# A change to a kernel

A Trainium2 kernel in raw Bass. Each change is traced through the code before it is run; then its result is given, and at the end why.

## The inputs

From the reference program:

~~~python
D_MODEL = 2048
BATCH = 1
SEQ = 256
DEPTH = 2
EPS = 1e-5
ROPE_THETA = 500000.0
BLOCK = 128
NEG_INF = -1e30
SWA_WINDOW = 128
A_Q_HEADS = 16
A_KV_HEADS = 4
A_HEAD_DIM = 64
A_Q_COLS = A_Q_HEADS * A_HEAD_DIM
A_KV_COLS = A_KV_HEADS * A_HEAD_DIM
B_WIDTH = 1024
CONV_WIDTH = 3
IN0_SPLITS = [A_Q_COLS, A_Q_COLS + A_KV_COLS, A_Q_COLS + 2 * A_KV_COLS,
              A_Q_COLS + 2 * A_KV_COLS + B_WIDTH, A_Q_COLS + 2 * A_KV_COLS + 2 * B_WIDTH]
IN0_COLS = A_Q_COLS + 2 * A_KV_COLS + 3 * B_WIDTH
MIX0_WIDTH = A_Q_COLS + B_WIDTH
C_Q_RANK = 512
C_HEADS = 16
C_HEAD_DIM = 128
IDX_HEADS = 16
IDX_HEAD_DIM = 64
INDEX_TOPK = 256
IN1_SPLITS = [C_Q_RANK, C_Q_RANK + C_HEAD_DIM, C_Q_RANK + 2 * C_HEAD_DIM,
              C_Q_RANK + 2 * C_HEAD_DIM + IDX_HEAD_DIM]
IN1_COLS = C_Q_RANK + 2 * C_HEAD_DIM + IDX_HEAD_DIM + IDX_HEADS
UQ_COLS = C_HEADS * C_HEAD_DIM + IDX_HEADS * IDX_HEAD_DIM
MIX1_WIDTH = C_HEADS * C_HEAD_DIM
PEER_HEADS = 8
PEER_N_KEYS = 128
def setup_inputs(seed: int = 0) -> dict:
    key = jax.random.key(seed)
    ks = jax.random.split(key, 24)
    f32 = jnp.float32
    def nrm(k, shape, scale):
        return jax.random.normal(k, shape, f32) * scale
    def gain(k, n):
        return 1.0 + 0.02 * jax.random.normal(k, (n,), f32)
    return {
        'x': jax.random.normal(ks[0], (BATCH, SEQ, D_MODEL), f32),
        'positions': jnp.broadcast_to(jnp.arange(SEQ, dtype=jnp.int32), (BATCH, SEQ)),
        'norm_mix0': gain(ks[1], D_MODEL),
        'w_in0': nrm(ks[2], (D_MODEL, IN0_COLS), D_MODEL ** -0.5),
        'sinks0': nrm(ks[3], (A_Q_HEADS,), 0.5),
        'conv_w0': nrm(ks[4], (CONV_WIDTH, B_WIDTH), CONV_WIDTH ** -0.5),
        'w_out0': nrm(ks[5], (MIX0_WIDTH, D_MODEL), MIX0_WIDTH ** -0.5),
        'norm_ffn0': gain(ks[6], D_MODEL),
        'peer_wq0': nrm(ks[7], (D_MODEL, PEER_HEADS * PEER_QDIM), D_MODEL ** -0.5),
        'peer_keys0': nrm(ks[8], (PEER_HEADS, 2, PEER_N_KEYS, PEER_HALF), PEER_HALF ** -0.5),
        'peer_u0': nrm(ks[9], (PEER_EXPERTS, D_MODEL), D_MODEL ** -0.5),
        'peer_v0': nrm(ks[10], (PEER_EXPERTS, D_MODEL), 0.25),
        'norm_mix1': gain(ks[11], D_MODEL),
        'w_in1': nrm(ks[12], (D_MODEL, IN1_COLS), D_MODEL ** -0.5),
        'g_qa1': gain(ks[13], C_Q_RANK),
        'w_uq1': nrm(ks[14], (C_Q_RANK, UQ_COLS), C_Q_RANK ** -0.5),
        'w_out1': nrm(ks[15], (MIX1_WIDTH, D_MODEL), MIX1_WIDTH ** -0.5),
        'norm_ffn1': gain(ks[16], D_MODEL),
        'peer_wq1': nrm(ks[17], (D_MODEL, PEER_HEADS * PEER_QDIM), D_MODEL ** -0.5),
        'peer_keys1': nrm(ks[18], (PEER_HEADS, 2, PEER_N_KEYS, PEER_HALF), PEER_HALF ** -0.5),
        'peer_u1': nrm(ks[19], (PEER_EXPERTS, D_MODEL), D_MODEL ** -0.5),
        'peer_v1': nrm(ks[20], (PEER_EXPERTS, D_MODEL), 0.25),
        'norm_final': gain(ks[21], D_MODEL),
    }
def setup_inputs(seed=0):
    import zlib
    import numpy as np
    out = dict(_drawn_inputs(seed))
    spreads = {}
    factors = {'sinks0': 3.546, 'g_qa1': 2.877, 'norm_ffn1': 3.737, 'norm_final': 2.76}
    for name, (base, spread) in spreads.items():
        noise = np.random.default_rng([zlib.crc32(name.encode()), seed]).standard_normal(out[name].shape)
        drawn = base * np.exp(spread * noise) if base else spread * noise
        out[name] = __import__('jax').numpy.asarray(drawn.astype(out[name].dtype))
    for name, factor in factors.items():
        out[name] = (out[name] * factor).astype(out[name].dtype)
    return out
~~~

## The kernel

This version passes the check below. Parts that the changes do not touch are left out, as marked.

~~~python
from contextlib import ExitStack
import numpy as np
import concourse.bass as bass
from concourse import mybir
P = 128
D = 2048
T = 256
NB = T // P
KT_ = D // P
CH = 512
EPS = 1e-5
NEG = -1e30
# ... lines 13 to 20 left out
PEER_H = 8
PEER_K = 16
NKEY = 128
SLOTS = PEER_H * PEER_K
# ... lines 25 to 31 stand in the diff
    for name, *row in (("in1", 8, 1, 2, 0), ("uq", 6, 2, 6, 0), ("out1", 16, 1, 0, 1), ("wq1", 16, 1, 4, 0))]
CONV_ORDER = (2, 3, 4, 5, 0, 1)
HALVES = 2 * len(CONV_ORDER)
CONV_BESIDE = [(2, 3), (4, 5), (6,), (7,), (8,), (9,), (10,), (11,)]
NORMS = [(0, (0, 1)), (1, (0,)), (1, (1,)), (2, (0,)), (3, (0,)), (2, (1,)), (3, (1,)),
         (4, (0,)), (4, (1,))]
SHARED = {1: 4, 3: 24, 5: 24}
DVE_COLS = 1024
# ... lines 40 to 54 left out
def added_after(name, b=0):
    return added_before(name, b) + next(row[5] for row in LARGE + SMALL if row[:2] == (name, b))
def gains_loaded(n):
    return 1 + sum(NORMS[i][0] != NORMS[i - 1][0] for i in range(1, n + 1))
# ... lines 59 to 62 left out
def program(nc, x, positions, norm_mix0, w_in0, sinks0, conv_w0, w_out0, norm_ffn0, peer_wq0,
            peer_keys0, peer_u0, peer_v0, norm_mix1, w_in1, g_qa1, w_uq1, w_out1, norm_ffn1,
            peer_wq1, peer_keys1, peer_u1, peer_v1, norm_final, out):
# ... lines 66 to 73 left out
    with ctx:
        def sb(name, shape, dt=fp32):
            return ctx.enter_context(nc.sbuf_tensor(name, shape, dt))
        def sem(name):
            return ctx.enter_context(nc.semaphore(name))
        X = sb("X", [P, NB, D])
        H = sb("H", [P, NB, D])
        HT = sb("HT", [P, KT_, T])
        MT = sb("MT", [P, KT_, T])
        PR = sb("PR", [P, 9216])
        A = sb("A", [P, 4096])
# ... lines 85 to 90 stand in the diff
        band = sb("band", [P, T])
        keep = sb("keep", [P, T])
        VB = sb("VB", [P, NB, P])
        ikdup = sb("ikdup", [P, P])
        iota16 = sb("iota16", [P, PEER_K])
        sinks_in = sb("sinks_in", [P, HEADS])
        sinks = sb("sinks", [P, HEADS])
        conv_w = sb("conv_w", [P, 3, 8])
        pos_i = sb("pos_i", [P, NB], i32)
        pos_f = sb("pos_f", [P, NB])
        halves = pos_f
        cosT = sb("cosT", [P, NB, HALF_ROT])
        sinT = sb("sinT", [P, NB, HALF_ROT])
        ang = sb("ang", [P, NB, HALF_ROT])
        turns = sb("turns", [P, NB, HALF_ROT])
        stat = sb("stat", [P, 8, NB])
        soft = sb("soft", [P, 2, 6, 4])
        iw = sb("iw", [P, NB, HEADS])
        score = sb("score", [P, T])
        max8 = sb("max8", [P, 8])
        gsum = sb("gsum", [P, 2, PEER_H])
        gate = sb("gate", [P, NB, SLOTS])
        eidx = sb("eidx", [P, NB, SLOTS], u32)
        dots16 = sb("dots16", [P, PEER_K])
        dots = sb("dots", [P, SLOTS])
        wgt = sb("wgt", [P, SLOTS])
        ps = ctx.enter_context(nc.psum_tensor("ps", [P, 8 * 512], fp32))
        def flat(t):
            return t[:, :, :].rearrange("p a b -> p (a b)")
        Hf, MTf = flat(H), flat(MT)
        QKV = PR[:, 0:3072].rearrange("p (b n) -> p b n", b=NB)
        GATES = PR[:, 3072:9216].rearrange("p (g t) -> p g t", t=T)
        PKT0 = PR[:, 4096:6144].rearrange("p (g n) -> p g n", n=NKEY)
# ... lines 124 to 136 stand in the diff
        QT0 = Hf[:, 2048:4096].rearrange("p (k t) -> p k t", t=T)
        rope_tmp0 = Hf[:, 0:2048].rearrange("p (k n) -> p k n", k=4)
        rope_tmp1 = MTf[:, 1024:2048].rearrange("p (k n) -> p k n", k=4)
        SC = [[A[:, 0:1024], A[:, 1024:2048]], [A[:, 0:1024]] * 2]
        PT = [[A[:, 2048:3072], A[:, 3072:4096]], [A[:, 1024:2048]] * 2]
        SC, PT = ([[t.rearrange("p (h k) -> p h k", h=4) for t in pair] for pair in both] for both in (SC, PT))
        IXL = [t.rearrange("p (h k) -> p h k", h=4) for t in (A[:, 0:1024], MTf[:, 1024:2048])]
        junk = kdup[:, :].bitcast(bf16)
        def inA(at, groups, n):
            return A[:, at:at + groups * n].rearrange("p (g n) -> p g n", n=n)
# ... lines 147 to 151 left out
        def wtile(slot):
            return wring[:, slot, :].rearrange("p (k n) -> p k n", n=CH)
        def small(t):
            return t.rearrange("p (k n) -> p k n", n=CH)
        rows_l0 = [PR[:, 2048:4096], PR[:, 6144:8192], A[:, 2048:4096], HTf[:, 2048:4096]]
        rows_l1 = [PR[:, 4096:6144], PR[:, 6144:8192], A[:, 2048:4096], MTf[:, 2048:4096]]
        tiles_l0 = [small(t) for t in rows_l0]
        def bank(i, n=1, w=512):
            return ps[:, i * 512:(i + n - 1) * 512 + w]
        def pair(q):
            return bank(2 * (q % 2), 2)
        last_h, last_x = bank(0, 4), bank(4, 4)
        part = bank(4, 2)
        diag = [t[:, at + i * P:at + (i + 1) * P] for t, at in ((KT, 512), (A, 1408)) for i in range(DIAGS // 2)]
        def landings(phase, n):
            return 16 * ((phase * SLOTS + n) // RING + 1)
        x_loaded, gain_loaded, small_loaded = sem("x_loaded"), sem("gain_loaded"), sem("small_loaded")
        keys_loaded, out_stored = sem("keys_loaded"), sem("out_stored")
        w_loaded = [sem(f"w_loaded{i}") for i in range(WSLOTS)]
        w_used = sem("w_used")
# ... lines 172 to 177 stand in the diff
        sq_done, var_ready, root_ready, h_ready = (sem("sq_done"), sem("var_ready"),
                                                   sem("root_ready"), sem("h_ready"))
        cq_sq, cq_var, cq_root, cq_ready = sem("cq_sq"), sem("cq_var"), sem("cq_root"), sem("cq_ready")
        tr_done, tr_copied = sem("tr_done"), sem("tr_copied")
        chunk_done, chunk_copied, chunk_added = sem("chunk_done"), sem("chunk_copied"), sem("chunk_added")
        half_done, half_copied = sem("half_done"), sem("half_copied")
        roped = sem("roped")
        xg_ready = sem("xg_ready")
        ix_done, ix_read, ix_weights, ix_summed = sem("ix_done"), sem("ix_read"), sem("ix_weights"), sem("ix_summed")
        keep_ready, den_ready = sem("keep_ready"), sem("den_ready")
        sc_done, sc_read, exp_done, prob_ready = (sem("sc_done"), sem("sc_read"), sem("exp_done"),
                                                  sem("prob_ready"))
        pt_done, pt_copied, pv_done, pv_copied = (sem("pt_done"), sem("pt_copied"), sem("pv_done"),
                                                  sem("pv_copied"))
        rs_done, best_ready, gexp_done, routed = (sem("rs_done"), sem("best_ready"),
                                                  sem("gexp_done"), sem("routed"))
        part_read = sem("part_read")
        heads_routed = sem("heads_routed")
        landed = [sem(f"landed{i}") for i in range(RING)]
        ring_free = sem("ring_free")
        dots_saved, dots_ready, gelu_ready = sem("dots_saved"), sem("dots_ready"), sem("gelu_ready")
        lifted = sem("lifted")
        half_summed, half_ready = sem("half_summed"), sem("half_ready")
        wgt_ready, diag_ready, pe_freed, merged = sem("wgt_ready"), sem("diag_ready"), sem("pe_freed"), sem("merged")
        vec_step, act_step, pool_step = sem("vec_step"), sem("act_step"), sem("pool_step")
        gains = [norm_mix0, norm_ffn0, norm_mix1, norm_ffn1, norm_final]
        keys_dram = [peer_keys0, peer_keys1]
        u_dram, v_dram = [peer_u0, peer_u1], [peer_v0, peer_v1]
        def transposes(stage, b=0):
            def pack(srcs, dst):
                return [(srcs[i:i + 4], dst(i)) for i in range(0, len(srcs), 4)]
            def cols(t, n, at=0):
                return [t[:, at + k * P:at + (k + 1) * P] for k in range(n)]
            if stage == "h0":
                return [e for c in range(NB) for e in pack(
                    cols(H[:, c, :], KT_), lambda i, c=c: HT[:, i:i + 4, c * P:(c + 1) * P])]
            if stage in ("h1", "h2", "h3"):
                return pack(cols(H[:, b, :], KT_), lambda i: HT1[:, i:i + 4, :])
            if stage == "x1":
                return pack(cols(XG, KT_), lambda i: HT1[:, i:i + 4, :])[3 * b:3 + b]
            if stage in ("q0", "q1"):
                return pack(cols(Q1, KT_), lambda i: PQT[:, i:i + 4, :])
            if stage == "keys0":
                return pack([PKN0[:, g, :] for g in range(2 * PEER_H)], lambda i: PKT0[:, i:i + 4, :])
            if stage == "keys1":
                return pack([PKN1[:, g, :] for g in range(2 * PEER_H)], lambda i: PKT1[:, i:i + 4, :])
            if stage == "cq":
                return pack(cols(C1, Q_RANK // P), lambda i: MT1[:, i:i + 4, :])
            if stage == "qk0":
                kd = kdup[:, :].rearrange("p (b g n) -> p b g n", b=NB, g=4)
                kt = KT[:, :].rearrange("p (g t) -> p g t", g=4)
                return [e for c in range(NB) for e in
                        pack(cols(QKV[:, c, :], 8), lambda i, c=c: QT0[:, i:i + 4, c * P:(c + 1) * P])
# ... lines 231 to 233 left out
            return (pack(cols(UQ, HEADS), lambda i: QT1[:, i:i + 4, :])
                    + pack(cols(UQ, 8, 2048), lambda i: IQT[:, i:i + 4, :])
# ... lines 236 to 238 left out
        def _(sp):
            def load_qkv_tile(n):
                sp.dma_start(wtile(n % WSLOTS), w_in0.rearrange("(h k p) n -> h p k n", h=2, p=P)
                             [n % 2][:, :, (n // 2) * CH:(n // 2 + 1) * CH]).then_inc(w_loaded[n % WSLOTS], 16)
            sp.dma_start(X[:, 0, :], x[0, 0:P, :]).then_inc(x_loaded, 16)
            sp.dma_start(gain[:, :], gains[0].partition_broadcast(P)).then_inc(gain_loaded, 16)
            sp.dma_start(X[:, 1, :], x[0, P:T, :]).then_inc(x_loaded, 16)
            load_qkv_tile(0)
            load_qkv_tile(1)
            with nc.allow_non_contiguous_dma(reason="a few small vectors laid over the partitions"):
                sp.dma_start(pos_i[:, :], positions.rearrange("o (b p) -> p (o b)", p=P)).then_inc(small_loaded, 16)
            sp.dma_start(sinks_in[:, :], sinks0.partition_broadcast(P)).then_inc(small_loaded, 16)
# ... lines 251 to 256 stand in the diff
                    for c in range(2):
                        for h in range(2):
                            n = n0 + 2 * c + h
                            sp.wait_ge(w_used, i * 4 + (n - WSLOTS + 1))
                            sp.dma_start(wtile(n % WSLOTS), w[h][:, :, bass.ds((i * 2 + (c0 + c)) * CH, CH)]
                                         ).then_inc(w_loaded[n % WSLOTS], 16)
            def load_gain(n):
                sp.wait_ge(h_ready, norm_before(n))
                sp.dma_start(gain[:, :], gains[NORMS[n][0]].partition_broadcast(P)).then_inc(gain_loaded, 16)
            for n in range(2, 6):
                if n >= WSLOTS:
                    sp.wait_ge(w_used, n - WSLOTS + 1)
                load_qkv_tile(n)
            load_gain(1)
# ... lines 271 to 274 left out
            def load_quarters(name, b, w, tiles):
                w = w.rearrange("(q k p) n -> q p k n", q=4, p=P)
                n0 = tiles_before(name, b)
                with sp.Fori(0, 4) as i:
                    for q in range(4):
                        slot = (n0 + q) % WSLOTS
                        sp.wait_ge(s_used, i * 4 + (n0 + q + 1))
                        sp.dma_start(tiles[slot], w[q][:, :, bass.ds(i * CH, CH)]).then_inc(s_loaded[slot], 16)
            sp.wait_ge(w_used, tiles_before("out0"))
            sp.wait_ge(pv_done, 8)
            sp.wait_ge(conv_done, 1)
            load_quarters("wq0", 0, peer_wq0, tiles_l0)
            def load_rows(name, b, w, rows):
                w = w.rearrange("(k p) n -> k p n", p=P)
                n0 = tiles_before(name, b)
                for k in range(KT_):
                    slot = (n0 + k) % WSLOTS
                    sp.wait_ge(s_used, n0 + k + 1)
                    sp.dma_start(rows[slot], w[k]).then_inc(s_loaded[slot], 16)
            load_rows("out0", 1, w_out0, rows_l0)
# ... lines 295 to 301 stand in the diff
                    sp.wait_ge(s_used, n + 1)
# ... lines 303 to 309 stand in the diff
                    sp.dma_start(rows_l1[n % WSLOTS], w[k][:, 0:D]).then_inc(s_loaded[n % WSLOTS], 16)
                    n += 1
                w = w_uq1.rearrange("(q k p) n -> q p k n", k=2, p=P)
                for q in range(2):
                    sp.wait_ge(s_used, n + 1)
                    sp.dma_start(rows_l1[n % WSLOTS].rearrange("p (k n) -> p k n", k=2), w[q][:, :, D:D + 1024]
                                 ).then_inc(s_loaded[n % WSLOTS], 16)
# ... lines 317 to 325 stand in the diff
                cols = slice(i * 1024, (i + 1) * 1024)
                sp.wait_ge(half_ready, i + 1)
                sp.dma_start(out[0, P:T, cols], H[:, 1, cols]).then_inc(out_stored, 16)
            sp.wait_ge(out_stored, 16 * 3)
        @block.gpsimd
        def _(pool):
# ... lines 332 to 338 left out
            nc.gpsimd.memset(ident[:, :], 0.0)
            link(nc.gpsimd.memset(band[:, :], 0.0))
            nc.gpsimd.affine_select(out=ident[:, :], in_=ident[:, :], compare_op=ALU.not_equal, fill=1.0,
# ... lines 342 to 348 left out
            def tap(w):
                return conv_w[:, w, :].unsqueeze(2).broadcast_to([P, 8, T])
            pool.wait_ge(small_loaded, 64)
            pool.wait_ge(half_copied, 8)
            link(nc.gpsimd.tensor_tensor(cg, cg, hx, ALU.mult))
            nc.gpsimd.tensor_tensor(hx, cg, tap(2), ALU.mult)
            link(nc.gpsimd.tensor_tensor(tmp, cg, tap(1), ALU.mult))
            link(nc.gpsimd.tensor_tensor(hx[:, :, 1:T], hx[:, :, 1:T], tmp[:, :, 0:T - 1], ALU.add))
            link(nc.gpsimd.tensor_tensor(tmp, cg, tap(0), ALU.mult))
# ... lines 358 to 360 left out
            nc.gpsimd.tensor_tensor(MTB[:, :, 8:16, :].rearrange("p b g t -> p g b t"), hx, bg,
                                    ALU.mult).then_inc(conv_done, 1)
# ... lines 363 to 365 left out
            def gather(layer, b, table, phase):
                for n in range(SLOTS):
# ... lines 368 to 370 left out
                    at = phase * SLOTS + n - RING
                    if at >= 0 and shared_before(at // SLOTS, at % SLOTS + 1):
                        pool.wait_ge(pe_freed, shared_before(at // SLOTS, at % SLOTS + 1))
# ... lines 374 to 384 left out
        def _(act):
# ... lines 386 to 390 left out
            def squares(n):
                for b in NORMS[n][1]:
                    nc.scalar.activation(H[:, b, :], X[:, b, :], ACT.Square,
                                         accum_out=stat[:, 0, b:b + 1]).then_inc(sq_done, 1)
                act.wait_ge(var_ready, n + 1)
                bs = slice(NORMS[n][1][0], NORMS[n][1][-1] + 1)
                nc.scalar.activation(stat[:, 3, bs], stat[:, 2, bs], ACT.Sqrt).then_inc(root_ready, 1)
            def copy_transposes(stage, b=0, banks=range(8)):
                n0 = tr_before(stage, b)
                for n, (srcs, dst) in enumerate(transposes(stage, b)):
                    act.wait_ge(tr_done, n0 + n + 1)
                    nc.scalar.copy(dst, bank(banks[n], w=len(srcs) * P).rearrange("p (g n) -> p g n", n=P)).then_inc(tr_copied, 1)
            def copy_queries(name):
                m0 = chunk_before(name)
                for i, (c, g, n) in enumerate([(0, 0, 2), (0, 2, 2), (1, 0, 4), (2, 0, 4), (3, 0, 4)]):
                    act.wait_ge(chunk_done, m0 + i + 1)
                    src = bank(4 * ((m0 + c) % 2) + g, n).rearrange("p (g n) -> p g n", n=512)[:, :, 0:P]
                    nc.scalar.copy(PQT[:, 4 * c + g:4 * c + g + n, :], src).then_inc(chunk_copied, 1)
            def copy_all_queries(layer, b):
                act.wait_ge(chunk_done, chunk_before(f"wq{layer}", b) + 1)
                for c in range(4):
                    nc.scalar.copy(Q1[:, c * CH:(c + 1) * CH], bank(c)).then_inc(chunk_copied, 1)
# ... lines 413 to 425 left out
            def exps(layer, q):
# ... lines 427 to 438 left out
                if layer:
                    act.wait_ge(den_ready, q - 7)
                    for h in range(4):
                        last = nc.scalar.activation(s[:, h, 0:nk * P], s[:, h, 0:nk * P], ACT.Identity,
                                                    scale=soft[:, pr, 5, h:h + 1])
                    last.then_inc(prob_ready, 1)
            def copy_out(layer, q):
# ... lines 446 to 449 left out
                src = (pair(q) if layer else bank(2, 2)).rearrange("p (h n) -> p h n", h=4)[:, :, 0:nk * P]
                nc.scalar.copy(PT[layer][pr][:, :, 0:nk * P], src).then_inc(pt_copied, 1)
# ... lines 452 to 454 left out
                src = pair(q)[:, 0:n * P] if layer else bank(4 + pr, w=n * P)
                nc.scalar.copy(dst, src.rearrange("p (h n) -> p h n", h=n)).then_inc(pv_copied, 1)
# ... lines 457 to 459 left out
            def gelus(layer, b):
                act.wait_ge(dots_ready, layer * NB + b + 1)
                nc.scalar.activation(gelu[:, :], dots[:, :], ACT.Gelu).then_inc(gelu_ready, 1)
            def diagonals(phase, n0, n1):
                act.wait_ge(wgt_ready, (phase + 1) // 2)
                for n in range(n0, n1):
# ... lines 466 to 468 left out
                    nc.scalar.activation(diag[k % DIAGS], ident[:, :], ACT.Identity,
                                         scale=wgt[:, n:n + 1]).then_inc(diag_ready, 1)
            act.wait_ge(x_loaded, 32)
            squares(0)
            copy_transposes("h0")
            act.wait_ge(angles_ready, 1)
            nc.scalar.activation(sinT[:, :, :], ang[:, :, :], ACT.Sin)
            nc.scalar.activation(cosT[:, :, :], ang[:, :, :], ACT.Sin, scale=0.5).then_inc(sines_ready, 1)
            for c in range(3):
                act.wait_ge(chunk_done, c + 1)
# ... lines 479 to 484 stand in the diff
                nc.scalar.copy(GATES[:, g:g + 2, :], bank(6 + n % 2).rearrange("p (g t) -> p g t", t=T)
                               ).then_inc(half_copied, 1)
            copy_half(0)
            copy_half(1)
            copy_transposes("qk0")
# ... lines 490 to 496 left out
            copy_transposes("x1", 0, XBANKS)
            copy_transposes("keys0", 0, range(4, 8))
            copy_transposes("x1", 1, XBANKS)
            for b in range(NB):
                act.wait_ge(chunk_added, added_after("out0", b))
                squares(1 + b)
                if b:
                    copy_transposes("h1", b)
# ... lines 505 to 514 left out
            for b in range(NB):
                act.wait_ge(merged, b + 1)
                squares(3 + 2 * b)
                copy_transposes("h2", b)
                act.wait_ge(chunk_done, chunk_before("in1", b) + 1)
                nc.scalar.copy(C1[:, 0:CH], bank(0)).then_inc(chunk_copied, 1)
                nc.scalar.copy(VB[:, b, :], bank(1)[:, P:2 * P])
                nc.scalar.copy(C1[:, CH:IN1_COLS], bank(1, w=IN1_COLS - CH)).then_inc(chunk_copied, 1)
                act.wait_ge(chunk_copied, copied_before("uq", b))
                nc.scalar.activation(A[:, 0:CH], C1[:, 0:CH], ACT.Square,
                                     accum_out=stat[:, 0, b:b + 1]).then_inc(cq_sq, 1)
                act.wait_ge(cq_var, b + 1)
                nc.scalar.activation(stat[:, 3, b:b + 1], stat[:, 2, b:b + 1], ACT.Sqrt).then_inc(cq_root, 1)
                copy_transposes("cq", b)
                m0 = chunk_before("uq", b)
                for c in range(6):
                    if c in (0, 4):
                        act.wait_ge(chunk_done, m0 + 1 + c // 4)
                    nc.scalar.copy(UQ[:, c * CH:(c + 1) * CH], bank(c)).then_inc(chunk_copied, 1)
                copy_transposes("qk1", b)
                relu_index(b)
# ... lines 536 to 542 stand in the diff
                gelus(b, 1 - b)
                copy_all_queries(1, b)
                diagonals(3 + 2 * b, SHARED[3 + 2 * b], 100)
                gate_exp(1, b)
                diagonals(3 + 2 * b, 100, SLOTS)
            act.wait_ge(routed, 4)
# ... lines 549 to 559 stand in the diff
                                     accum_out=halves[:, i:i + 1]).then_inc(sq_done, 1)
            act.wait_ge(var_ready, 9)
            nc.scalar.activation(stat[:, 3, 1:2], stat[:, 2, 1:2], ACT.Sqrt).then_inc(root_ready, 1)
        @block.tensor
        def _(pe):
            def transpose_bank(bank0, srcs):
                for i, s in enumerate(srcs):
                    last = nc.tensor.transpose(ps[:, bank0 * 512 + i * P:bank0 * 512 + (i + 1) * P], s, ident[:, :])
                last.then_inc(tr_done, 1)
            def transpose_stage(stage, b=0):
                n0 = tr_before(stage, b)
                banks = transposes(stage, b)
# ... lines 572 to 577 stand in the diff
            def chunk_tile(m, tile, lhs, k0, count, width=CH, tokens=None):
                for k in range(tile.shape[1]):
                    kk = k0 + k
                    flags = dict(start=(kk == 0), stop=(kk == count - 1))
                    if tokens:
                        for g in range(4):
                            last = nc.tensor.matmul(bank(4 * (m % 2) + g, w=tokens), tile[:, k, g * P:(g + 1) * P],
                                                    lhs[:, kk, :], **flags)
                    else:
                        for b in range(lhs.shape[2] // P):
                            last = nc.tensor.matmul(bank(4 * (m % 2) + b, w=width), lhs[:, kk, b * P:(b + 1) * P],
                                                    tile[:, k, 0:width], **flags)
                return last
            def conv_half(n):
# ... lines 592 to 594 left out
                for g in (0, 1):
                    at = (6 + n % 2) * 512 + g * T
                    for t in range(2):
                        slot = (n0 + t) % WSLOTS
                        pe.wait_ge(w_loaded[slot], 16 * ((n0 + t) // WSLOTS + 1))
                        for k in range(8):
                            c = (n % 2 * 2 + g) * P
                            last = nc.tensor.matmul(ps[:, at:at + T], wtile(slot)[:, k, c:c + P], HT[:, 8 * t + k, :],
# ... lines 603 to 610 left out
            def out0_loop():
                n, m0, done = tiles_before("out0"), chunk_before("out0"), added_before("out0")
                for c in range(4):
                    pe.wait_ge(chunk_added, done + c - 1)
                    for t in range(2):
# ... lines 616 to 618 left out
                        chunk_tile(m0 + c, wtile(n % WSLOTS), MTB[:, 0, :, :], 8 * t, KT_).then_inc(w_used, 1)
# ... lines 620 to 625 left out
                pe.wait_ge(chunk_added, done + 3)
# ... lines 627 to 709 left out
                n, q0 = tiles_before("out1", b), 8 + 4 * b
# ... lines 711 to 724 left out
            def weigh_part(phase):
                n0 = SHARED[phase]
                for n in range(n0, SLOTS):
# ... lines 728 to 730 left out
                    for c in range(2):
                        at = DVE_COLS + c * CH
# ... lines 733 to 742 left out
            def queries_and_scores():
                n, m0, c0 = tiles_before("wq0", 0), chunk_before("wq0"), copied_before("wq0")
                for i in range(2):
                    for t in range(4):
                        slot = (n + t) % WSLOTS
                        pe.wait_ge(s_loaded[slot], 16 * ((n + t) // WSLOTS + 1))
                        for k in range(4):
                            for g in (2 * i, 2 * i + 1):
                                last = nc.tensor.matmul(bank(4 * (m0 % 2) + g, w=P), tiles_l0[slot][:, k, g * P:(g + 1) * P],
# ... lines 752 to 760 left out
                    for g in (0, 1):
                        at = 2048 * (m0 % 2) + i * 512 + g * NKEY
                        last = nc.tensor.matmul(ps[:, at:at + NKEY], PQT[:, 2 * i + g, :], PKT0[:, 2 * i + g, :],
                                                start=True, stop=True)
                    last.then_inc(rs_done, 1)
                for c in range(1, 4):
                    if c >= 2:
                        pe.wait_ge(part_read, c - 1)
                    for t in range(4):
                        pe.wait_ge(s_loaded[n % WSLOTS], 16 * (n // WSLOTS + 1))
                        chunk_tile(m0 + c, tiles_l0[n % WSLOTS], HT1, 4 * t, KT_, tokens=P).then_inc(s_used, 1)
# ... lines 772 to 774 left out
                    for g in range(4):
                        at = 2048 * ((m0 + c) % 2) + g * NKEY
                        last = nc.tensor.matmul(ps[:, at:at + NKEY], PQT[:, 4 * c + g, :], PKT0[:, 4 * c + g, :],
# ... lines 778 to 782 left out
            pe.wait_ge(h_ready, 2)
            transpose_stage("h0")
            for c in range(3):
                if c >= 2:
                    pe.wait_ge(chunk_copied, c - 1)
                for t in range(2):
                    n = 2 * c + t
# ... lines 790 to 795 stand in the diff
            pe.wait_ge(roped, 1)
            transpose_stage("qk0")
            attention0()
# ... lines 799 to 801 left out
            pe.wait_ge(chunk_added, added_after("out0", 1))
            pe.wait_ge(h_ready, norm_before(3))
            pe.wait_ge(part_read, 4)
            transpose_stage("h1", 1)
            all_queries(0, 1, rows_l0)
# ... lines 807 to 812 stand in the diff
                    pe.wait_ge(s_loaded[n % WSLOTS], 16 * (n // WSLOTS + 1))
                    for k in range(2):
                        for c, width in enumerate((CH, IN1_COLS - CH)):
                            at = k * IN1_COLS + c * CH
                            last = nc.tensor.matmul(bank(c, w=width), HT1[:, 2 * q + k, :],
                                                    rows_l1[n % WSLOTS][:, at:at + width],
# ... lines 819 to 824 left out
                transpose_stage("cq", b)
                done = copied_before("uq", b)
                for k in range(4):
                    pe.wait_ge(s_loaded[n % WSLOTS], 16 * (n // WSLOTS + 1))
                    for c in range(4):
                        last = nc.tensor.matmul(bank(c), MT1[:, k, :], rows_l1[n % WSLOTS][:, c * CH:(c + 1) * CH],
# ... lines 831 to 834 left out
                for q in range(2):
                    pe.wait_ge(s_loaded[n % WSLOTS], 16 * (n // WSLOTS + 1))
                    for k in range(2):
                        for c in range(2):
                            at = k * 1024 + c * CH
                            last = nc.tensor.matmul(bank(4 + c), MT1[:, 2 * q + k, :],
                                                    rows_l1[n % WSLOTS][:, at:at + CH],
# ... lines 842 to 847 left out
                transpose_stage("qk1", b)
                def sum_index(g):
                    pe.wait_ge(ix_weights, 4 * b + g + 1)
                    for i in range(4):
                        last = nc.tensor.matmul(bank(4, w=(b + 1) * P), diag[4 * (g % 2) + i],
# ... lines 853 to 855 left out
                for g in range(4):
                    if g >= 2:
                        pe.wait_ge(ix_read, 4 * b + g - 1)
                    for i in range(4):
                        h = 4 * g + HEAD_OF_PLACE[0][i]
                        r = 64 * (h % 2)
                        at = (g % 2) * 1024 + i * T
                        last = nc.tensor.matmul(ps[:, at:at + (b + 1) * P], IQT[r:r + 64, h // 2, :],
                                                KT[r:r + 64, T:T + (b + 1) * P], start=True, stop=True)
                    last.then_inc(ix_done, 1)
                    if g:
                        sum_index(g - 1)
# ... lines 868 to 880 stand in the diff
            V = nc.vector
            def link(ins):
                steps[0] += 1
# ... lines 884 to 886 left out
            V.memset(wgt[:, :], 0.0).then_inc(chunk_added, 2)
            def inverse_root(bs, width, summed, n_sum, var, root, n):
                st = [stat[:, i, bs] for i in range(6)]
                dve.wait_ge(summed, n_sum)
                link(V.tensor_scalar(st[1], st[0], 1.0 / width, EPS, ALU.mult, ALU.add))
                V.reciprocal(st[2], st[1]).then_inc(var, 1)
                dve.wait_ge(root, n)
                link(V.tensor_tensor(st[4], st[3], st[3], ALU.mult))
                link(V.tensor_tensor(st[4], st[4], st[1], ALU.mult))
                link(V.tensor_scalar(st[4], st[4], -0.5, 1.5, ALU.mult, ALU.add))
                link(V.tensor_tensor(st[5], st[3], st[4], ALU.mult))
            def norm(n):
# ... lines 899 to 909 stand in the diff
                half = dim // 8
                a, b_ = v[:, :, :, 0:half], v[:, :, :, half:2 * half]
                step = HALF_ROT // half
                shape = [P, blocks, heads, half]
                cs = cos[:, :, 0:HALF_ROT:step].unsqueeze(2).broadcast_to(shape)
                sn = sin[:, :, 0:HALF_ROT:step].unsqueeze(2).broadcast_to(shape)
                t = [tmp[:, i, 0:blocks * heads * half].rearrange("p (b h d) -> p b h d", b=blocks, h=heads)
                     for i in range(4)]
                V.tensor_tensor(t[0], a, cs, ALU.mult)
                V.tensor_tensor(t[1], b_, sn, ALU.mult)
                V.tensor_tensor(t[2], b_, cs, ALU.mult)
                link(V.tensor_tensor(t[3], a, sn, ALU.mult))
                V.tensor_tensor(a, t[0], t[1], ALU.subtract)
                link(V.tensor_tensor(b_, t[2], t[3], ALU.add))
            def mask_scores(q):
# ... lines 925 to 929 left out
                src = ps[:, 0:1024].rearrange("p (h k) -> p h k", h=4)[:, :, 0:nk * P]
                s = SC[0][pr][:, :, 0:nk * P]
                link(V.scalar_tensor_tensor(out=s, in0=src, scalar=64.0 ** -0.5,
                                            in1=band[:, T - nk * P:T].unsqueeze(1).broadcast_to([P, 4, nk * P]),
                                            op0=ALU.mult, op1=ALU.add))
                link(V.reduce_max(soft[:, pr, 4, :], s, AX.X))
                hs = sinks[:, 4 * g:4 * g + 4]
                link(V.tensor_tensor(soft[:, pr, 4, :], soft[:, pr, 4, :], hs, ALU.max))
                V.tensor_tensor(soft[:, pr, 2, :], hs, soft[:, pr, 4, :], ALU.subtract)
                V.tensor_scalar(soft[:, pr, 0, :], soft[:, pr, 4, :], -1.0, None, ALU.mult).then_inc(sc_read, 1)
            def normalise(q):
                pr, nk = q % 2, (q % 8) // 4 + 1
                dve.wait_ge(exp_done, q + 1)
                den = soft[:, pr, 1, :]
                link(V.tensor_tensor(den, den, soft[:, pr, 3, :], ALU.add))
                link(V.reciprocal(soft[:, pr, 5, :], den))
                s = SC[0][pr][:, :, 0:nk * P]
                V.tensor_tensor(s, s, soft[:, pr, 5, :].unsqueeze(2).broadcast_to([P, 4, nk * P]),
                                ALU.mult).then_inc(prob_ready, 1)
            def largest(q):
# ... lines 950 to 954 left out
                V.tensor_scalar(soft[:, pr, 0, :], soft[:, pr, 4, :], -float(P) ** -0.5, None, ALU.mult).then_inc(sc_read, 1)
            def denominators(q):
                dve.wait_ge(exp_done, q + 1)
                V.reciprocal(soft[:, q % 2, 5, :], soft[:, q % 2, 1, :]).then_inc(den_ready, 1)
# ... lines 959 to 1022 left out
            def gates(layer, b):
# ... lines 1024 to 1027 left out
                V.tensor_tensor(gt, gt, gsum[:, 1, :].unsqueeze(2).broadcast_to([P, PEER_H, PEER_K]),
                                ALU.mult).then_inc(routed, 1)
# ... lines 1030 to 1038 left out
            def first_route(c):
                rest, *scratch = (MTf[:, i * CH:(i + 1) * CH] for i in range(4))
                rest = rest.rearrange("p (g n) -> p g n", n=NKEY)
                at = 4 * (chunk_before("wq0") % 2)
# ... lines 1043 to 1050 left out
                s = bank(at ^ 4 * (c % 2)).rearrange("p (g n) -> p g n", n=NKEY)
# ... lines 1052 to 1058 left out
            def dot(b, phase, i, s, to):
                dve.wait_ge(ring_free, i * PEER_K + (phase * SLOTS + s + RING))
                dve.wait_ge(landed[s % RING], i * 32 + 16 * (phase * SLOTS // RING + s // RING + 1))
                V.tensor_tensor_reduce(out=junk, in0=ring[:, s % RING, :],
                                       in1=last_h if phase == 6 else H[:, b, :], scale=1.0, scalar=0.0,
                                       op0=ALU.mult, op1=ALU.add, accum_out=to).then_inc(ring_free, 1)
            def weigh(b, phase, i, s, weight):
                dve.wait_ge(ring_free, i * PEER_K + (phase * SLOTS + s + RING))
                dve.wait_ge(landed[s % RING], i * 32 + 16 * (phase * SLOTS // RING + s // RING + 1))
                cols = DVE_COLS if i * PEER_K + s >= SHARED.get(phase, SLOTS) else D
                acc = last_x if phase == 7 else X[:, b, 0:cols]
                V.scalar_tensor_tensor(out=acc, in0=ring[:, s % RING, 0:cols], scalar=weight, in1=acc,
                                       op0=ALU.mult, op1=ALU.add).then_inc(ring_free, 1)
            def last_weigh(phase):
# ... lines 1073 to 1075 left out
                for i in range(2):
                    cols = slice(i * 1024, (i + 1) * 1024)
                    last = V.scalar_tensor_tensor(out=last_x[:, cols], in0=ring[:, n % RING, cols], scalar=wgt[:, n:n + 1],
                                                  in1=last_x[:, cols], op0=ALU.mult, op1=ALU.add)
# ... lines 1080 to 1082 left out
            def last_norm():
                dve.wait_ge(sq_done, norm_before(9) + 1)
                link(V.tensor_tensor(stat[:, 0, 1:2], halves[:, 0:1], halves[:, 1:2], ALU.add))
                inverse_root(slice(1, 2), D, sq_done, norm_before(9) + 1, var_ready, root_ready, 9)
# ... lines 1087 to 1093 stand in the diff
                    for n in range(SLOTS):
                        dot(b, phase, n // PEER_K, n % PEER_K, dots[:, n:n + 1])
                        if n % 4 == 3:
                            between(n // 4)
# ... lines 1098 to 1108 left out
                V.tensor_copy(wgt[:, 0:1], dots[:, 0:1]).then_inc(dots_ready, 1)
                dve.wait_ge(gelu_ready, o + 1)
                V.tensor_tensor(wgt[:, :], gelu[:, :], gate[:, b, :], ALU.mult).then_inc(wgt_ready, 1)
                dve.wait_ge(wgt_ready, o + 1)
            def expert_sum(b, phase, between=None):
# ... lines 1114 to 1126 left out
                if phase in SHARED:
                    dve.wait_ge(pe_freed, shared_before(phase, SLOTS))
                    cols = X[:, b, DVE_COLS:D]
                    V.tensor_tensor(cols, part, cols, ALU.add).then_inc(merged, 1)
                    dve.wait_ge(merged, (phase + 1) // 2)
# ... lines 1132 to 1169 left out
            dve.wait_ge(gain_loaded, 16 * gains_loaded(1))
            for c in range(4):
                dve.wait_ge(chunk_done, m0 + c + 1)
                at = slice(c * CH, (c + 1) * CH)
                V.tensor_tensor(X[:, 0, at], bank(4 * ((m0 + c) % 2)), X[:, 0, at], ALU.add).then_inc(chunk_added, 1)
                dve.wait_ge(chunk_added, added_before("out0") + c + 1)
                V.tensor_tensor(XG[:, at], X[:, 0, at], gain[:, at], ALU.mult).then_inc(xg_ready, 1)
# ... lines 1177 to 1179 left out
            def mix_pieces(b):
# ... lines 1181 to 1183 left out
                V.scalar_tensor_tensor(out=C1[:, 0:CH], in0=C1[:, 0:CH], scalar=stat[:, 5, b:b + 1],
                                       in1=gain_q[:, :], op0=ALU.mult, op1=ALU.mult).then_inc(cq_ready, 1)
# ... lines 1186 to 1197 left out
                V.tensor_scalar(iw[:, b, :].rearrange("p (g o e) -> p g o e", o=2, e=2),
                                C1[:, 832:848].rearrange("p (g e o) -> p g o e", o=2, e=2),
                                float(HEADS) ** -0.5 * 64.0 ** -0.5, None, ALU.mult).then_inc(roped, 1)
# ... lines 1201 to 1222 left out
            def out_pieces(layer, b):
                dve.wait_ge(chunk_done, chunk_before(f"out{layer}", b) + 1)
                V.tensor_tensor(X[:, b, :], bank(4, 4), X[:, b, :], ALU.add).then_inc(chunk_added, 1)
                yield
                dve.wait_ge(chunk_added, added_after(f"out{layer}", b))
                norm(4 + 2 * b if layer else 2)
# ... lines 1229 to 1234 left out
            def paced(pieces, at, finish=True):
                def between(place):
                    if place in at:
# ... lines 1238 to 1248 left out
            pieces = first_pieces()
            expert_dots(0, 0, 0, paced(pieces, tuple(range(9)) + (11, 12), finish=False))
            expert_sum(0, 1, paced(pieces, range(0, 26, 2)))
            for b in range(NB):
# ... lines 1253 to 1262 stand in the diff
         "peer_keys0", "peer_u0", "peer_v0", "norm_mix1", "w_in1", "g_qa1", "w_uq1", "w_out1", "norm_ffn1",
         "peer_wq1", "peer_keys1", "peer_u1", "peer_v1", "norm_final"]
def kernel(**inputs):
    import concourse.bacc as _bacc
# ... lines 1267 to 1277 left out
~~~

## The check

Each version is built for the chip and then run in the instruction-level simulator with its race detector on. The run must end, and the outputs must be finite and agree with the reference within bounds. A version can fail by a data race, a semaphore race, a deadlock, NaN or inf, wrong values, a read of memory that it has not written, or a refusal by the build. The simulator fills memory that was never written with NaN and refuses most reads of bytes that still belong to an earlier tile. The race detector takes semaphore waits and drains, with what follows from them, as order. Queue order serves between TensorE's matmuls and transposes, except in the row-tile case below; on another engine it does not order a compute instruction's write after an earlier compute instruction's read, whatever the distance. It also counts as data races, when nothing orders them, two engines on one PSUM bank and 32-partition quadrant, reads included; two matmuls from different row tiles of one tiling mode into one bank and quadrant; and two Pool instructions in which different Q7 cores both read or both write the same 16 partitions, the cores being counted from each operand's start partition. A wait on an engine's compute instruction covers its earlier compute instructions. Most reads of SBUF or PSUM bytes last written under another tensor's name are refused, padding included.

## Change 1, to the kernel above

~~~diff
--- before.py
+++ after.py
@@ -25,7 +25,7 @@
 RING = 8
 WSLOTS = 4
 TRANSPOSES = [("h0", 0, 8), ("qk0", 0, 6), ("x1", 0, 3), ("keys0", 0, 4), ("x1", 1, 1), ("h1", 1, 4), ("q0", 1, 4)] + [
-    (name, b, n) for b in (0, 1) for name, n in (("h2", 4), ("cq", 1), ("qk1", 7), ("keys1", 4), ("h3", 4), ("q1", 4))]
+    (name, b, n) for b in (0, 1) for name, n in (("h2", 4), ("cq", 1), ("qk1", 7), ("keys1", 4 * (1 - b)), ("h3", 4), ("q1", 4))]
 LARGE = [("in0_qkv", 0, 6, 3, 3, 0), ("in0_conv", 0, 12, 0, 0, 0), ("out0", 0, 8, 4, 0, 4)]
 SMALL = [("wq0", 0, 16, 5, 5, 0), ("out0", 1, 16, 1, 0, 1), ("wq0", 1, 16, 1, 4, 0)] + [
     (name, b, *row) for b in (0, 1)
@@ -85,6 +85,7 @@
         ring = sb("ring", [P, RING, D])
         gain = sb("gain", [P, D])
         gain_q = sb("gain_q", [P, Q_RANK])
+        gainT = sb("gainT", [P, 3, KT_])
         kdup = sb("kdup", [P, 1024])
         KT = sb("KT", [P, 1024])
         ident = sb("ident", [P, P])
@@ -124,13 +125,15 @@
         PKN0 = Hf[:, 2048:4096].rearrange("p (g n) -> p g n", n=NKEY)
         C1, UQ = PR[:, 0:IN1_COLS], PR[:, IN1_COLS:IN1_COLS + 3072]
         PQT = PR[:, 0:2048].rearrange("p (g t) -> p g t", t=P)
-        PKT1 = PR[:, 2048:4096].rearrange("p (g n) -> p g n", n=NKEY)
+        PKT1 = gain[:, :].rearrange("p (g n) -> p g n", n=NKEY)
+        gain_rows = MTf[0:KT_, 2048:2048 + 3 * P].rearrange("p (i n) -> p i n", n=P)
         IQT = PR[:, 8192:9216].rearrange("p (g t) -> p g t", t=P)
         HTf = flat(HT)
         HT1 = HTf[:, 0:2048].rearrange("p (k t) -> p k t", t=P)
         QT1 = HTf[:, 2048:4096].rearrange("p (h t) -> p h t", t=P)
         PKN1 = QT1
         Q1 = HTf[:, 0:2048]
+        last_gain = HTf[:, 0:2048]
         XG = PR[:, 0:2048]
         MTB = MTf.rearrange("p (b k t) -> p b k t", b=NB, t=P)
         MT1 = MTB[:, 0, :, :]
@@ -172,6 +175,7 @@
         s_loaded = [sem(f"s_loaded{i}") for i in range(WSLOTS)]
         s_used = sem("s_used")
         keys1_loaded = sem("keys1_loaded")
+        rows_loaded, rows_turned, gain_spread = sem("rows_loaded"), sem("rows_turned"), sem("gain_spread")
         consts_ready = sem("consts_ready")
         conv_done = sem("conv_done")
         angles_ready, sines_ready = sem("angles_ready"), sem("sines_ready")
@@ -251,6 +255,8 @@
             with nc.allow_non_contiguous_dma(reason="a few small vectors laid over the partitions"):
                 sp.dma_start(conv_w[:, :, :], conv_w0.rearrange("w (c p) -> p w c", p=P)).then_inc(small_loaded, 16)
             sp.dma_start(gain_q[:, :], g_qa1.partition_broadcast(P)).then_inc(small_loaded, 16)
+            for i in range(3):
+                sp.dma_start(gain_rows[:, i, :], gains[2 + i].rearrange("(k p) -> k p", p=P)).then_inc(rows_loaded, 16)
             def load_chunks(n0, w, c0, chunks):
                 w = w.rearrange("(h k p) n -> h p k n", h=2, p=P)
                 with sp.Fori(0, chunks // 2) as i:
@@ -295,7 +301,6 @@
             load_rows("wq0", 1, peer_wq0, rows_l0)
             for b in range(NB):
                 sp.wait_ge(routed, b + 2)
-                load_gain(3 + 2 * b)
                 n = tiles_before("in1", b)
                 w = w_in1.rearrange("(q k p) n -> q p k n", k=2, p=P)
                 for q in range(8):
@@ -303,7 +308,6 @@
                     sp.dma_start(rows_l1[n % WSLOTS][:, 0:2 * IN1_COLS].rearrange("p (k n) -> p k n", k=2), w[q]
                                  ).then_inc(s_loaded[n % WSLOTS], 16)
                     n += 1
-                load_gain(4 + 2 * b)
                 w = w_uq1.rearrange("(k p) n -> k p n", p=P)
                 for k in range(4):
                     sp.wait_ge(s_used, n + 1)
@@ -317,9 +321,9 @@
                     n += 1
                 load_rows("out1", b, w_out1, rows_l1)
                 sp.wait_ge(pv_done, 8 + 4 * (b + 1))
-                sp.dma_start(PKN1, peer_keys1.rearrange("h c n d -> n (h c) d")).then_inc(keys1_loaded, 16)
+                if b == 0:
+                    sp.dma_start(PKN1, peer_keys1.rearrange("h c n d -> n (h c) d")).then_inc(keys1_loaded, 16)
                 load_rows("wq1", b, peer_wq1, rows_l1)
-            load_gain(7)
             sp.wait_ge(h_ready, norm_before(8))
             sp.dma_start(out[0, 0:P, :], H[:, 0, :]).then_inc(out_stored, 16)
             for i in range(2):
@@ -479,6 +483,10 @@
                 for b in range(NB):
                     last = nc.scalar.copy(QKV[:, b, c * CH:(c + 1) * CH], bank(4 * (c % 2) + b))
                 last.then_inc(chunk_copied, 1)
+                if c == 1:
+                    act.wait_ge(rows_turned, 1)
+                    nc.scalar.copy(gainT[:, :, :], bank(7, w=3 * KT_).rearrange("p (i k) -> p i k", k=KT_)
+                                   ).then_inc(rows_turned, 1)
             def copy_half(n):
                 act.wait_ge(half_done, n + 1)
                 g = 4 * CONV_ORDER[n // 2] + 2 * (n % 2)
@@ -536,7 +544,8 @@
                 for q in range(8 + 4 * b, 12 + 4 * b):
                     exps(1, q)
                     copy_out(1, q)
-                copy_transposes("keys1", b)
+                if b == 0:
+                    copy_transposes("keys1", b)
                 act.wait_ge(chunk_added, added_after("out1", b))
                 squares(4 + 2 * b)
                 copy_transposes("h3", b)
@@ -549,11 +558,13 @@
             for c in range(4):
                 nc.scalar.copy(bank(c), H[:, 1, c * CH:(c + 1) * CH]).then_inc(lifted, 1)
             act.wait_ge(merged, 3)
-            squares(7)
             for c in range(4):
                 nc.scalar.copy(bank(4 + c), X[:, 1, c * CH:(c + 1) * CH]).then_inc(lifted, 1)
             gelus(1, 1)
-            nc.scalar.activation(soft[:, 0, 0, 0:1], ident[:, 0:1], ACT.Sqrt)
+            act.wait_ge(gain_spread, 5)
+            for c in range(4):
+                nc.scalar.copy(last_gain[:, c * CH:(c + 1) * CH], bank(c)).then_inc(lifted, 1)
+            squares(7)
             for i in range(2):
                 act.wait_ge(half_summed, i + 1)
                 nc.scalar.activation(H[:, 1, i * 1024:(i + 1) * 1024], last_x[:, i * 1024:(i + 1) * 1024], ACT.Square,
@@ -572,6 +583,12 @@
                 for n, (srcs, dst) in enumerate(banks):
                     transpose_bank(n, srcs)
                 pe.wait_ge(tr_copied, n0 + len(banks))
+            def spread_gain(i, bank0):
+                for k in range(KT_):
+                    at = bank0 * 512 + k * P
+                    last = nc.tensor.matmul(ps[:, at:at + P], gainT[:, i, k:k + 1].broadcast_to([P, P]), ident[:, :],
+                                            start=True, stop=True)
+                last.then_inc(gain_spread, 1)
             def chunk_ends(used, count):
                 pe.wait_ge(used, count)
                 pe.nop(nofuse=True).then_inc(chunk_done, 1)
@@ -790,6 +807,12 @@
                     pe.wait_ge(w_loaded[n % WSLOTS], 16 * (n // WSLOTS + 1))
                     chunk_tile(c, wtile(n % WSLOTS), HT, 8 * t, KT_).then_inc(w_used, 1)
                 chunk_ends(w_used, 2 * c + 2)
+                if c == 1:
+                    pe.wait_ge(rows_loaded, 48)
+                    for i in range(3):
+                        last = nc.tensor.transpose(ps[:, 7 * 512 + i * KT_:7 * 512 + (i + 1) * KT_], gain_rows[:, i, :],
+                                                   ident[0:KT_, 0:KT_])
+                    last.then_inc(rows_turned, 1)
             pe.wait_ge(chunk_copied, 3)
             conv_half(0)
             conv_half(1)
@@ -807,6 +830,8 @@
             key_scores(PKT0, 2, 1)
             for b in range(NB):
                 n, done = tiles_before("in1", b), copied_before("in1", b)
+                pe.wait_ge(merged, b + 1)
+                spread_gain(0, 4)
                 pe.wait_ge(h_ready, norm_before(4 + 2 * b))
                 transpose_stage("h2", b)
                 for q in range(8):
@@ -868,13 +893,16 @@
                 sum_index(3)
                 pe.wait_ge(ix_read, 4 * b + 4)
                 attention1(b)
-                pe.wait_ge(keys1_loaded, 16 * (b + 1))
-                pe.wait_ge(chunk_added, added_after("out1", b))
-                transpose_stage("keys1", b)
+                spread_gain(1, 0)
                 pe.wait_ge(h_ready, norm_before(5 + 2 * b))
+                if b == 0:
+                    pe.wait_ge(keys1_loaded, 16)
+                    transpose_stage("keys1", b)
                 transpose_stage("h3", b)
                 all_queries(1, b, rows_l1)
                 key_scores(PKT1, 3 + b, 3 + 2 * b)
+            pe.wait_ge(dots_ready, 4)
+            spread_gain(2, 0)
         @block.vector
         def _(dve):
             steps = [0]
@@ -899,11 +927,16 @@
                 blocks = NORMS[n][1]
                 inverse_root(slice(blocks[0], blocks[-1] + 1), D, sq_done, norm_before(n + 1), var_ready,
                              root_ready, n + 1)
-                dve.wait_ge(gain_loaded, 16 * gains_loaded(n))
+                if n < 3:
+                    dve.wait_ge(gain_loaded, 16 * gains_loaded(n))
+                else:
+                    dve.wait_ge(gain_spread, n - 2)
+                if n == 7:
+                    dve.wait_ge(lifted, 12)
                 for b in blocks:
                     V.scalar_tensor_tensor(out=H[:, b, :], in0=X[:, b, :],
                                            scalar=stat[:, 5, b:b + 1],
-                                           in1=gain[:, :], op0=ALU.mult, op1=ALU.mult).then_inc(h_ready, 1)
+                                           in1=gain[:, :] if n < 3 else bank(4 * (n % 2), 4) if n < 7 else last_gain, op0=ALU.mult, op1=ALU.mult).then_inc(h_ready, 1)
                 dve.wait_ge(h_ready, norm_before(n + 1))
             def rope(v, cos, sin, tmp):
                 _, blocks, heads, dim = v.shape
@@ -1087,7 +1120,7 @@
                 for i in range(2):
                     cols = slice(i * 1024, (i + 1) * 1024)
                     V.scalar_tensor_tensor(out=H[:, 1, cols], in0=last_x[:, cols], scalar=stat[:, 5, 1:2],
-                                           in1=gain[:, cols], op0=ALU.mult, op1=ALU.mult).then_inc(half_ready, 1)
+                                           in1=last_gain[:, cols], op0=ALU.mult, op1=ALU.mult).then_inc(half_ready, 1)
             def expert_dots(layer, b, phase, between=None):
                 o = layer * NB + b
                 if between:
@@ -1253,10 +1286,10 @@
                 pieces = block_pieces(b)
                 expert_dots(b, 1 - b, 2 + 2 * b, paced(pieces, MIX_AT, finish=False))
                 expert_sum(1 - b, 3 + 2 * b, paced(pieces, OUT_AT))
-            norm(7)
             dve.wait_ge(lifted, 4)
             expert_dots(1, 1, 6)
             dve.wait_ge(lifted, 8)
+            norm(7)
             expert_sum(1, 7)
             last_norm()
 NAMES = ["x", "positions", "norm_mix0", "w_in0", "sinks0", "conv_w0", "w_out0", "norm_ffn0", "peer_wq0",
~~~

### Trace

1. The diff, hunk by hunk.
 - `TRANSPOSES`: `keys1` has 4 banks for b=0 and 0 for b=1.
 - New SBUF `gainT` [128,3,16], 192 bytes a partition.
 - `PKT1` moves from `PR[:, 2048:4096]` to `gain`. `gain_rows` is `MTf[0:16, 2048:2432]`. `last_gain` is `HTf[:, 0:2048]`.
 - New semaphores `rows_loaded`, `rows_turned`, `gain_spread`.
 - SP: three loads of `gain_rows`; `load_gain` calls from `3 + 2 * b` up are removed; `PKN1` is loaded for b=0 only.
 - ACT: at `c == 1`, bank 7 is copied to `gainT`; `keys1` copies for b=0 only; near the end, `last_gain` copies come from banks 0-3, and `squares(7)` moves after them.
 - PE: `spread_gain`; a transpose of `gain_rows` into bank 7; `spread_gain(0, 4)`, `spread_gain(1, 0)`, `spread_gain(2, 0)`; the `keys1` transposes move behind the wait on `h_ready`, and the wait on `added_after("out1", b)` goes.
 - DVE: `norm` waits on `gain_spread` for n≥3 and reads PSUM or `last_gain`; `norm(7)` moves after `lifted` 8; the last output uses `last_gain`.

2. Loading and turning the gains. Three DMAs add 48 to `rows_loaded`, and PE waits for exactly 48, so all have landed. Each row block is [16,128], and its transpose with `ident[0:16, 0:16]` is [128,16], giving 48 columns of bank 7. Is bank 7 free? Chunk 1 uses banks 4 and 5. The `h0` banks were released by `pe.wait_ge(tr_copied, n0 + len(banks))`. The next printed writer of bank 7 is `conv_half(1)`, after `pe.wait_ge(chunk_copied, 3)`. The third `chunk_copied` follows the `gainT` copy on ACT, so that wait covers the read of bank 7. It also covers the write of `gainT` before any `spread_gain`.

3. Can `rows_turned` be met by a wrong increment? PE adds 1, ACT waits for 1, and only then does ACT add 1 itself. Nobody waits for 2, and ACT's increment follows its own wait. No ambiguity here.

4. Could `gain_rows` be overwritten early? Those bytes are the first token groups of `MTB[:, 1]`. The Pool result goes to `MTB[:, :, 8:16, :]`, which is 1024:2048 and 3072:4096 of `MTf`, so it is disjoint. Pool's `tmp` is defined in lines left out; nothing printed collides.

5. Values of `spread_gain`. The stationary operand repeats column k of `gainT` 128 times and the moving operand is `ident`, so out[m,n] = gainT[n,i,k] = gain[k*128+n]. Sixteen writes of 128 columns fill four banks. Each has start=True, which clears flags over its bank, but no element is accumulated onto later, so data stays. The layout matches `bank(.., 4)`.

6. Counts of `gain_spread`: b=0 gives 1 for n=3 (banks 4-7) and 2 for n=4 (banks 0-3). b=1 gives 3 for n=5 and 4 for n=6. The last gives 5 for n=7. `dve.wait_ge(gain_spread, n - 2)` and `4 * (n % 2)` agree with these. The DVE op takes X from SBUF and one tensor from PSUM, within the limit of one PSUM tensor input that the Trainium skill states in "PSUM — Partial Sum Buffer".

7. `spread_gain(0, 4)` against DVE's read of `part` in banks 4-5: `pe.wait_ge(merged, b + 1)` comes after that add. Then PE's `h_ready` wait orders DVE's gain read before later writes of banks 4-7. Where key scores lie is in lines left out.

8. `spread_gain(1, 0)` follows `attention1(b)`, whose tail is partly left out. The out1 result is in `bank(4, 4)`, disjoint from banks 0-3. Does the removed `chunk_added` wait leave banks 4-7 open? `norm(4 + 2 * b)` runs after `dve.wait_ge(chunk_added, added_after(...))`, and PE's `h_ready` wait follows that norm, so DVE's read is ordered.

9. Who releases that `h_ready` wait for b=0? PE's order is now: `spread_gain(1, 0)`, `pe.wait_ge(h_ready, norm_before(5 + 2 * b))`, then `pe.wait_ge(keys1_loaded, 16)` and `transpose_stage("keys1", b)`. Counting blocks of NORMS, norms 0 to 4 give 2+1+1+1+1 = 6. The same counting gives 2 before norm 1, matching the printed `pe.wait_ge(h_ready, 2)`. So PE needs 6, and the sixth increment is `norm(4)` on DVE.

10. `norm(4)` starts with `inverse_root(..., sq_done, norm_before(n + 1), ...)`, so it needs the sixth `sq_done`. That increment comes from `squares(4 + 2 * b)` on ACT, which for b=0 is `squares(4)`. ACT's `squares(3)` supplies only the fifth.

11. ACT's order for b=0 is `exps`/`copy_out` for q=8..11, then `if b == 0: copy_transposes("keys1", b)`, then `act.wait_ge(chunk_added, ...)`, then `squares(4)`. `copy_transposes` begins with `act.wait_ge(tr_done, n0 + 0 + 1)`. Could an earlier stage supply that count? Every earlier bank in `TRANSPOSES` has a matching `tr_done` increment and is already counted in `n0`; the `gain_rows` transposes increment `rows_turned`, not `tr_done`. Only the first bank of PE's `keys1` stage gives it.

12. The cycle: PE holds at `h_ready` ≥ 6 before the `keys1` transposes. DVE's `norm(4)` holds at `sq_done` ≥ 6. ACT holds at `tr_done` ≥ n0+1 before `squares(4)`. The Trainium skill calls ScalarE's queue strict FIFO in "TensorE: Matmul & The Clock Gate", so `squares(4)` cannot pass the waiting copy. Before the change the `keys1` transposes stood ahead of PE's `h_ready` wait, which broke the ring. No schedule avoids it now.

13. Remaining places. `PKT1` in `gain` is written after norm 2's and XG's reads, with `load_gain(1)` the last gain DMA, and is kept for b=1, so skipping the second load is consistent. At the end ACT lifts banks 0-3 (`lifted` 4) and DVE runs phase-6 dots from them. `dots_ready` 4 then frees PE to write banks 0-3, and ACT copies them after `gain_spread` 5, reaching 12. `norm(7)` waits for 12 and needs `squares(7)`, which ACT issues after those copies with no DVE dependence other than `dots_ready`. That tail has no cycle. `last_gain` overwrites `HT1`/`Q1` bytes whose PE readers precede `spread_gain(2, 0)`.

14. Weighing. The printed early accesses are ordered and the operands legal. One fault is certain: the PE-DVE-ACT ring at b=0 of layer 1, from moving the `keys1` transposes behind `h_ready` on PE but leaving their copies ahead of `squares(4)` on ACT. The forecast is a hang there, possibly already found when the kernel is built.

Verdict before the run: it deadlocks (chance of passing: 3 in 100).

### Result

The version deadlocked.

~~~text
DeadlockException: Deadlock detected!
simulate(): machine quiescent with 23 timeline(s) still parked — deadlock:
  core 0 I-12541: parked on SemWait { wait: SyncWait { sync_type: semaphore, id: 123, ant_name: Some("sq_done"), wait_mode: sem_ge_imm, wait_value: Some(6), wait_reg: None }, receive_overhead_ns: 7 }
  core 0 I-2227: parked on SemWait { wait: SyncWait { sync_type: semaphore, id: 168, ant_name: Some("ring_free"), wait_mode: sem_ge_imm, wait_value: Some(369), wait_reg: None }, receive_overhead_ns: 8 }
  core 0 I-359: parked on SemWait { wait: SyncWait { sync_type: semaphore, id: 114, ant_name: Some("s_used"), wait_mode: sem_ge_imm, wait_value: Some(83), wait_reg: None }, receive_overhead_ns: 0 }
  core 0 I-6105: parked on SemWait { wait: SyncWait { sync_type: semaphore, id: 131, ant_name: Some("tr_done"), wait_mode: sem_ge_imm, wait_value: Some(43), wait_reg: None }, receive_overhead_ns: 8 }
[cut]
~~~

## Trying a fix

Step 12's ring: DVE's `norm(4)` is parked at `sq_done` 6, and ACT's first `keys1` copy at `tr_done` 42+1=43. PE's line is presumably cut. Moving the copies behind `squares(4 + 2 * b)` matches PE's order, which protects the gain `norm(4)` reads from banks 0-3.

~~~diff
--- before.py
+++ after.py
@@ -545,8 +545,8 @@
                     exps(1, q)
                     copy_out(1, q)
+                act.wait_ge(chunk_added, added_after("out1", b))
+                squares(4 + 2 * b)
                 if b == 0:
                     copy_transposes("keys1", b)
-                act.wait_ge(chunk_added, added_after("out1", b))
-                squares(4 + 2 * b)
                 copy_transposes("h3", b)
                 gelus(b, 1 - b)
~~~

ACT can now give the sixth `sq_done` once the out1 sum is added; DVE then releases PE's `h_ready` wait, and PE makes the `keys1` banks that ACT copies next. The `tr_done` order stays `keys1`, then `h3`, and no count changes. The remaining risk lies in code the hang kept from running: the second block's spread gains, `PKT1` kept in `gain`, and the tail with `last_gain`. The printed orderings there hold, so a pass is likely. Chance of passing: 86 in 100.

The patched version passed the check.

The pass confirms that the order of ACT's `keys1` copies closed the ring, and that the parts behind it, down to `last_gain`, hold in the simulator; the patched version was not run on a chip. The patch cures the fault and keeps the change whole. Change 1 had already put the `keys1` transposes behind `norm(4)` on PE; the patch moves only their copies on ACT, and these can no longer come before `squares(4)`.

## Why change 1 failed

The rule comes from the code: no wait passes without its increment, and an engine's program order puts everything behind a parked wait out of reach. Before the change PE's `keys1` stage stood ahead of the `h_ready` wait, so ACT's copies could finish before the squares. The skill's page on debugging hangs names unsatisfiable semaphore waits as a cause, so a chip would hang too (not run).

The trace in hindsight. The forecast was right. Steps 9 to 12 decided it.

Step 13 has one false phrase, "no DVE dependence other than `dots_ready`". ACT also passes `act.wait_ge(merged, 3)` before `squares(7)`, and `merged` is incremented by DVE in `expert_sum`. That increment precedes the phase 6 dots, so the tail still has no ring.

Steps 4, 7 and 8 lean partly on left-out lines: Pool's `tmp`, the key scores' banks and the end of `attention1`. The deadlock does not test the end of the kernel. The patched version keeps those lines and passes, which settles these doubts for the simulator only.

To carry over. When one engine's stage is moved behind a wait, follow that wait's increment through the other engines. Check that none of them first needs the moved stage's own output, such as an in-order copy standing ahead of the squares that the norm needs.
